# A change to a kernel

A Trainium2 kernel in Tile. Each change is traced through the code before it is run; then its result is given, and at the end why.

## The inputs

From the reference program:

~~~python
D_MODEL = 1024
BATCH = 1
SEQ = 512
DEPTH = 2
CHUNK = 64
QBLK = 128
POOL_WIDTH = D_MODEL
POOL_GROUPS = 4
POOL_GROUP = POOL_WIDTH // POOL_GROUPS
POOL_WINDOWS = (2, 4, 8, 16)
DIFF_QK_DIM = 128
DIFF_V_DIM = 2 * DIFF_QK_DIM
DIFF_HEADS = D_MODEL // DIFF_V_DIM
DIFF_QK_WIDTH = DIFF_HEADS * 2 * DIFF_QK_DIM
DIFF_V_WIDTH = DIFF_HEADS * DIFF_V_DIM
ROT_DIM = DIFF_QK_DIM // 4
ROPE_THETA = 500000.0
N_BRANCHES = 2
IN_WIDTH = POOL_WIDTH + 2 * DIFF_QK_WIDTH + DIFF_V_WIDTH + N_BRANCHES * D_MODEL
FFN_HIDDEN = -(-8 * D_MODEL // (3 * 256)) * 256
NORM_EPS = 1e-6
kernel_name = "hybrid_pool_diffattn_gated_block"
_drawn_inputs = setup_inputs
def setup_inputs(seed: int = 0) -> dict:
    key = jax.random.key(seed)
    ks = jax.random.split(key, 16)
    f32 = jnp.float32
    nrm = lambda k, shp, std: jax.random.normal(k, shp, f32) * std
    return {
        "x": jax.random.normal(ks[0], (BATCH, SEQ, D_MODEL), f32),
        "norm1_g": 1.0 + nrm(ks[1], (DEPTH, D_MODEL), 0.02),
        "w_in": nrm(ks[2], (DEPTH, D_MODEL, IN_WIDTH), D_MODEL ** -0.5),
        "q_norm_g": 1.0 + nrm(ks[3], (DEPTH, DIFF_QK_DIM), 0.02),
        "k_norm_g": 1.0 + nrm(ks[4], (DEPTH, DIFF_QK_DIM), 0.02),
        "lam_q1": nrm(ks[5], (DEPTH, DIFF_QK_DIM), 0.1),
        "lam_k1": nrm(ks[6], (DEPTH, DIFF_QK_DIM), 0.1),
        "lam_q2": nrm(ks[7], (DEPTH, DIFF_QK_DIM), 0.1),
        "lam_k2": nrm(ks[8], (DEPTH, DIFF_QK_DIM), 0.1),
        "subln_g": 1.0 + nrm(ks[9], (DEPTH, DIFF_V_DIM), 0.02),
        "pool_w": nrm(ks[10], (DEPTH, POOL_GROUPS, POOL_GROUP, POOL_GROUP), POOL_GROUP ** -0.5),
        "pool_scale": 1.0 + nrm(ks[11], (DEPTH, POOL_WIDTH), 0.02),
        "w_out": nrm(ks[12], (DEPTH, D_MODEL, D_MODEL), D_MODEL ** -0.5),
        "norm2_g": 1.0 + nrm(ks[13], (DEPTH, D_MODEL), 0.02),
        "w_ffn_in": nrm(ks[14], (DEPTH, D_MODEL, 2 * FFN_HIDDEN), D_MODEL ** -0.5),
        "w_ffn_out": nrm(ks[15], (DEPTH, FFN_HIDDEN, D_MODEL), FFN_HIDDEN ** -0.5),
    }
def setup_inputs(seed=0):
    import zlib
    import numpy as np
    out = dict(_drawn_inputs(seed))
    spreads = {}
    factors = {'q_norm_g': 6.743,
     'k_norm_g': 6.864,
     'lam_k2': 4.866,
     'subln_g': 5.255,
     'pool_scale': 4.975,
     'norm2_g': 3.154}
    for name, (base, spread) in spreads.items():
        noise = np.random.default_rng([zlib.crc32(name.encode()), seed]).standard_normal(out[name].shape)
        drawn = base * np.exp(spread * noise) if base else spread * noise
        out[name] = __import__('jax').numpy.asarray(drawn.astype(out[name].dtype))
    for name, factor in factors.items():
        out[name] = (out[name] * factor).astype(out[name].dtype)
    return out
~~~

## The kernel

This version passes the check below.

~~~python
import heapq
import math
from contextlib import ExitStack
import concourse.bass as bass
import concourse.tile as tile
from concourse import mybir
from concourse.masks import make_identity
from concourse._compat import with_exitstack
F32 = mybir.dt.float32
F32R = mybir.dt.float32r
AF = mybir.ActivationFunctionType
ALU = mybir.AluOpType
AX = mybir.AxisListType
PSUM = bass.MemoryType.PSUM
P = 128
D = 1024
S = 512
L = 2
NT = S // P
KD = D // P
HEADS = 4
QK = 128
VD = 256
CHUNK = 64
ROT = 32
HALF = ROT // 2
THETA = 500000.0
FF = 2816
EPS = 1e-6
WINDOWS = (2, 4, 8, 16)
MASKED = -3.0e38
ROUNDS = ((0, 8), (8, 16), (16, 22))
R_QG, R_KG, R_LAM, R_SG, R_PS = 0, 128, 256, 768, 1024
R_END = 2048
ORDER = (3, 2, 1, 0)
HIDDEN_AT = {0: ("qk", 4), 4: ("v", 2), 6: ("u", 2), 8: ("m", 2), 10: ("qk", 4), 14: ("v", 2), 16: ("u", 2), 18: ("m", 2),
             20: ("qk", 4)}
COLUMN = 1 / 2.4
QK_WAIT, SCORE_WAIT, PROB_WAIT, AV_WAIT, NORM_WAIT, MERGE_WAIT, POOL_WAIT = 6500, 16000, 9000, 3500, 5000, 3500, 7000
def out_heads(i):
    return ORDER[i:i + 1] if i < 2 else ORDER[2:] if i == 3 else ()
def weight_plan():
    plan = []
    def block(name, layer, cols, k0=0, k1=KD):
        for k in range(k0, k1, 2):
            plan.append((name, layer, k, cols))
    def span(*parts):
        return [c for a, n in parts for c in range(a, a + n)]
    def qk(j):
        return span((1024 + 256 * j, 256), (2048 + 256 * j, 256))
    def vg(j):
        return span((3072 + 256 * j, 256), (5120 + 256 * j, 256))
    def ug(j):
        return span((256 * j, 256), (4096 + 256 * j, 256))
    for layer in range(L):
        def first(j):
            block("w_in", layer, qk(j))
            block("w_in", layer, vg(j))
        def second(i):
            block("w_in", layer, ug(ORDER[i]))
            for cb in range(2):
                for j in out_heads(i):
                    block("w_out", layer, span((512 * cb, 512)), 2 * j, 2 * j + 2)
        for i, j in enumerate(ORDER):
            first(j)
            if i:
                second(i - 1)
        second(len(ORDER) - 1)
        def ffn_in(f):
            block("w_ffn_in", layer, span((P * f, 256), (FF + P * f, 256)))
        def ffn_out(f0, f1):
            for cb in range(2):
                block("w_ffn_out", layer, span((512 * cb, 512)), f0, f1)
        for r, (f0, f1) in enumerate(ROUNDS):
            for f in range(f0, f1, 2):
                ffn_in(f)
                if r and f == f0:
                    ffn_out(*ROUNDS[r - 1])
        ffn_out(*ROUNDS[-1])
    return plan
@with_exitstack
def trunk_kernel(
    ctx: ExitStack,
    tc: tile.TileContext,
    x: bass.AP,
    wts: bass.AP,
    pool_w: bass.AP,
    gains: bass.AP,
    rows: bass.AP,
    tables: bass.AP,
    out: bass.AP,
):
    nc = tc.nc
    const = ctx.enter_context(tc.tile_pool(name="const", bufs=1))
    sb = ctx.enter_context(tc.tile_pool(name="sb", bufs=1))
    ps = ctx.enter_context(tc.tile_pool(name="ps", bufs=1, space=PSUM))
    def mm_ps():
        return ps.tile([P, 512], F32, name="mm", tag="mm", bufs=3)
    def s_ps():
        return ps.tile([P, 512], F32, name="sc", tag="sc", bufs=2)
    def tr_ps():
        return ps.tile([P, 512], F32, name="tr", tag="tr", bufs=2)
    oy = ps.tile([P, 2, VD], F32, name="oy", tag="oy")
    turns = [0]
    def o_ps():
        turns[0] += 1
        return oy[:, turns[0] % 2, :]
    res = [sb.tile([P, D], F32, name=f"res{t}", tag=f"res{t}") for t in range(NT)]
    ident = const.tile([P, P], F32, name="ident")
    mhalf = const.tile([P, 4], F32, name="mhalf")
    gain_sb = const.tile([P, L * 2 * KD], F32, name="gain_sb")
    tab = const.tile([P, 2 * NT * ROT + 4 * 16], F32, name="tab")
    cos_t = tab[:, :NT * ROT].rearrange("p (t r) -> p t r", t=NT)
    sin_t = tab[:, NT * ROT:2 * NT * ROT].rearrange("p (t r) -> p t r", t=NT)
    inv_t = tab[:, 2 * NT * ROT:].rearrange("p (j c) -> p j c", j=4)
    qkg = [const.tile([P, 2 * QK], F32, name=f"qkg{i}") for i in range(L)]
    sg = [const.tile([P, VD], F32, name=f"sg{i}") for i in range(L)]
    lams = [sb.tile([P, 2, 2, QK], F32, name="lv", tag="up", bufs=2) for i in range(L)]
    neglam = [const.tile([P, 1], F32, name=f"nl{i}") for i in range(L)]
    def spread(row):
        return row.partition_broadcast(P)
    def lambdas():
        for layer in range(L):
            lam_init = 0.8 - 0.6 * math.exp(-0.3 * layer)
            lv, nl = lams[layer], neglam[layer]
            lp = sb.tile([P, 2, QK], F32, name="lp", tag="qn", bufs=3)
            nc.vector.tensor_mul(lp, lv[:, :, 0, :], lv[:, :, 1, :])
            l2 = const.tile([P, 2], F32, name=f"l2{layer}")
            nc.vector.tensor_reduce(l2, lp, axis=AX.X, op=ALU.add)
            nc.scalar.activation(l2, l2, AF.Exp)
            nc.vector.tensor_sub(nl, l2[:, 1:2], l2[:, 0:1])
            nc.vector.tensor_scalar_add(nl, nl, -lam_init)
    plan = weight_plan()
    at = [0]
    def split(hi, lo, src):
        nc.scalar.copy(hi, src)
        nc.vector.tensor_sub(lo, src, hi.bitcast(F32))
    def split_scaled(hi, lo, src, scale):
        nc.scalar.activation(hi, src, AF.Copy, scale=scale)
        nc.vector.scalar_tensor_tensor(lo, src, scale, hi.bitcast(F32), op0=ALU.mult, op1=ALU.subtract)
    def piece(gain=None):
        i = at[0]
        at[0] += 1
        raw = sb.tile([P, 2, 512], F32, name="raw", tag="raw", bufs=3)
        nc.sync.dma_start(raw.rearrange("p a b -> p (a b)"), wts[i])
        hi = sb.tile([P, 2, 512], F32R, name="whi", tag="whi", bufs=8)
        lo = sb.tile([P, 2, 512], F32R, name="wlo", tag="wlo", bufs=8)
        if gain is None:
            split(hi, lo, raw)
        else:
            for a in range(2):
                split_scaled(hi[:, a, :], lo[:, a, :], raw[:, a, :], gain[:, plan[i][2] + a:plan[i][2] + a + 1])
        return hi, lo
    def wblock(n, gain=None):
        got = []
        for _ in range(n // 2):
            hi, lo = piece(gain)
            got += [(hi[:, a, :], lo[:, a, :]) for a in range(2)]
        return got
    clock = [0.0]
    waiting = []
    count = [0]
    running = [False]
    def later(delay, what):
        heapq.heappush(waiting, (clock[0] + delay, count[0], what))
        count[0] += 1
    def run_due(done=None):
        if running[0]:
            return
        running[0] = True
        while waiting and (waiting[0][0] <= clock[0] if done is None else not done()):
            heapq.heappop(waiting)[2]()
        running[0] = False
        assert done is None or done()
    def product(acc, pairs):
        n = len(pairs)
        for i, ((ah, al), (bh, bl)) in enumerate(pairs):
            run_due()
            nc.tensor.matmul(acc, lhsT=ah, rhs=bl, start=i == 0, stop=False)
            nc.tensor.matmul(acc, lhsT=ah, rhs=bh, start=False, stop=False)
            nc.tensor.matmul(acc, lhsT=al, rhs=bh, start=False, stop=i == n - 1)
            clock[0] += 3 * acc.shape[-1] * COLUMN
    def transpose(dst, src):
        nc.tensor.transpose(dst, src, ident)
        clock[0] += 2 * P * COLUMN
    def rsqrt_mean(ss, n, width, times=(1.0,)):
        r = sb.tile([P, width], F32, name="r", tag="r", bufs=4)
        part = width // len(times)
        for i, f in enumerate(times):
            cs = slice(i * part, (i + 1) * part)
            nc.vector.tensor_scalar(r[:, cs], ss[:, cs], 1.0 / (n * f * f), EPS / (f * f), op0=ALU.mult, op1=ALU.add)
        nc.gpsimd.tensor_tensor(r, r, mhalf[:, :width], op=ALU.pow)
        return r
    def small(name, width=1):
        return sb.tile([P, width], F32, name=name, tag=name, bufs=4)
    ready = set()
    def need(*keys):
        run_due(lambda: all(k in ready for k in keys))
    def normed(key, t, xh, xl):
        xs = sb.tile([P, D], F32, name="xs", tag="mj", bufs=2)
        ss = small("ss")
        nc.scalar.activation(xs, res[t], AF.Square, accum_out=ss)
        r = rsqrt_mean(ss, D, 1)
        nc.vector.tensor_scalar_mul(xs, res[t], r)
        def turn():
            for half in range(2):
                tp = tr_ps()
                for i in range(4):
                    k = half * 4 + i
                    transpose(tp[:, i * P:(i + 1) * P], xs[:, k * P:(k + 1) * P])
                tv = tp.rearrange("p (k c) -> p k c", k=4)
                ks = slice(half * 4, half * 4 + 4)
                split(xh[:, ks, t * P:(t + 1) * P], xl[:, ks, t * P:(t + 1) * P], tv)
            ready.add((key, t))
        later(NORM_WAIT, turn)
    def new_xT():
        xh = sb.tile([P, KD, S], F32R, name="xh", tag="xh")
        xl = sb.tile([P, KD, S], F32R, name="xl", tag="xl")
        return xh, xl
    def pair(name, tag, n):
        return [sb.tile([P, n, S], F32R, name=name + part, tag=tag, bufs=2) for part in "hl"]
    def rotate(qn, t):
        ca = cos_t[:, t, :].unsqueeze(1).broadcast_to([P, 4, ROT])
        m1 = sb.tile([P, 4, ROT], F32, name="m1", tag="m1", bufs=2)
        m2 = sb.tile([P, 4, ROT], F32, name="m2", tag="m2", bufs=2)
        nc.vector.tensor_mul(m1, qn[:, :, :ROT], ca)
        for a in range(2):
            sa = sin_t[:, t, a * HALF:(a + 1) * HALF].unsqueeze(1).broadcast_to([P, 4, HALF])
            b = (1 - a) * HALF
            nc.vector.tensor_mul(m2[:, :, a * HALF:(a + 1) * HALF], qn[:, :, b:b + HALF], sa)
        nc.vector.tensor_add(qn[:, :, :ROT], m1, m2)
    def token(t):
        return slice(t * P, (t + 1) * P)
    nc.scalar.dma_start(res[0], x[token(0), :])
    nc.scalar.dma_start(gain_sb, gains)
    make_identity(nc, ident)
    nc.gpsimd.memset(mhalf, -0.5)
    xh, xl = new_xT()
    normed("x0", 0, xh, xl)
    first = wblock(KD, gain_sb[:, :KD])
    for t in range(1, NT):
        nc.sync.dma_start(res[t], x[token(t), :])
        normed("x0", t, xh, xl)
    nc.sync.dma_start(tab, tables)
    for i in range(L):
        nc.sync.dma_start(qkg[i], spread(rows[i][R_QG:R_QG + 2 * QK]))
        nc.sync.dma_start(sg[i], spread(rows[i][R_SG:R_SG + VD]))
        nc.sync.dma_start(lams[i].rearrange("p a b c -> p (a b c)"), spread(rows[i][R_LAM:R_LAM + 4 * QK]))
    for layer in range(L):
        lam_init = 0.8 - 0.6 * math.exp(-0.3 * layer)
        g1 = gain_sb[:, (2 * layer) * KD:(2 * layer + 1) * KD]
        g2 = gain_sb[:, (2 * layer + 1) * KD:(2 * layer + 2) * KD]
        def x_tok(t):
            return [(xh[:, k, token(t)], xl[:, k, token(t)]) for k in range(KD)]
        def x_all(t0=0, t1=NT):
            return [(xh[:, k, t0 * P:t1 * P], xl[:, k, t0 * P:t1 * P]) for k in range(KD)]
        def cut(pairs, c0, c1):
            return [(h[:, c0:c1], l[:, c0:c1]) for h, l in pairs]
        def attention(j):
            qh, ql = pair("q", "qk", 4)
            vh, vl = pair("v", "v", 2)
            tb = sb.tile([P, NT, VD], F32, name="tb", tag="tb")
            mj = sb.tile([P, NT, VD], F32, name="mj", tag="mj", bufs=2)
            def v_at(v, t):
                return v[:, t // 2, t % 2 * VD:(t % 2 + 1) * VD]
            def turn(t, qn):
                tp = tr_ps()
                for h in range(4):
                    transpose(tp[:, h * P:(h + 1) * P], qn[:, h, :])
                split(qh[:, :, token(t)], ql[:, :, token(t)], tp.rearrange("p (h c) -> p h c", h=4))
                later(SCORE_WAIT, lambda: scores(t))
            def scores(t):
                width = (t + 1) * P
                prob = []
                st = small("st", 2)
                mx = small("mx", 2)
                for c in range(2):
                    sc = s_ps()
                    product(sc[:, :width], [(
                        (qh[:, c, token(t)], ql[:, c, token(t)]), (qh[:, 2 + c, :width], ql[:, 2 + c, :width]))])
                    nc.vector.memset(sc[:CHUNK, width - CHUNK:width], MASKED)
                    nc.vector.tensor_reduce(mx[:, c:c + 1], sc[:, :width], axis=AX.X, op=ALU.max, negate=True)
                    pr = sb.tile([P, S], F32, name="pr", tag=f"pr{c}", bufs=2)
                    nc.scalar.activation(pr[:, :width], sc[:, :width], AF.Exp, bias=mx[:, c:c + 1], accum_out=st[:, c:c + 1])
                    prob.append(pr[:, :width])
                rc = small("rc", 2)
                nc.vector.reciprocal(rc, st)
                nc.vector.tensor_mul(rc[:, 1:2], rc[:, 1:2], neglam[layer])
                nc.vector.tensor_scalar_mul(prob[1], prob[1], rc[:, 1:2])
                nc.vector.scalar_tensor_tensor(prob[0], prob[0], rc[:, 0:1], prob[1], op0=ALU.mult, op1=ALU.add)
                later(PROB_WAIT, lambda: turn_prob(t, prob[0]))
                ready.add((layer, j, "s", t))
            def turn_prob(t, pr):
                tp = tr_ps()
                for k in range(t + 1):
                    transpose(tp[:, token(k)], pr[:, token(k)])
                ah = sb.tile([P, S], F32R, name="ah", tag="ah")
                al = sb.tile([P, S], F32R, name="al", tag="al")
                width = (t + 1) * P
                split(ah[:, :width], al[:, :width], tp[:, :width])
                later(AV_WAIT, lambda: weighted(t, ah, al))
            def weighted(t, ah, al):
                if (layer, j, "v", t) not in ready:
                    later(1000, lambda: weighted(t, ah, al))
                    return
                o = o_ps()
                product(o, [((ah[:, token(k)], al[:, token(k)]), (v_at(vh, k), v_at(vl, k))) for k in range(t + 1)])
                ss = small("sso")
                nc.scalar.activation(mj[:, t, :], o, AF.Square, accum_out=ss)
                r = rsqrt_mean(ss, VD, 1, (1.0 - lam_init,))
                nc.vector.scalar_tensor_tensor(mj[:, t, :], o, r, sg[layer], op0=ALU.mult, op1=ALU.mult)
                nc.vector.scalar_tensor_tensor(mj[:, t, :], tb[:, t, :], 1.0, mj[:, t, :], op0=ALU.add, op1=ALU.mult)
                ready.add((layer, j, "mj", t))
            w = wblock(KD, g1) if layer or j != ORDER[0] else first
            for t in range(NT):
                need((f"x{layer}", t))
                acc = mm_ps()
                product(acc, list(zip(x_tok(t), w)))
                qn = sb.tile([P, 4, QK], F32, name="qn", tag="qn", bufs=3)
                ss = small("ss4", 4)
                for h in range(4):
                    nc.scalar.activation(qn[:, h, :], acc[:, h * QK:(h + 1) * QK], AF.Square, accum_out=ss[:, h:h + 1])
                r = rsqrt_mean(ss, QK, 4, (QK ** -0.5, 1.0))
                for h in range(4):
                    g = qkg[layer][:, h // 2 * QK:(h // 2 + 1) * QK]
                    nc.vector.scalar_tensor_tensor(
                        qn[:, h, :], acc[:, h * QK:(h + 1) * QK], r[:, h:h + 1], g, op0=ALU.mult, op1=ALU.mult)
                rotate(qn, t)
                later(QK_WAIT, lambda t=t, qn=qn: turn(t, qn))
            w = wblock(KD, g1)
            if not layer and j == ORDER[0]:
                lambdas()
            for t in range(NT):
                acc = mm_ps()
                product(acc, list(zip(x_tok(t), w)))
                split(v_at(vh, t), v_at(vl, t), acc[:, :VD])
                nc.scalar.activation(tb[:, t, :], acc[:, VD:], AF.Tanh, scale=0.5)
                ready.add((layer, j, "v", t))
            return mj
        def pool_weights(j):
            raw = sb.tile([P, 2, VD], F32, name="pwr", tag="raw", bufs=3)
            nc.scalar.dma_start(raw.rearrange("p a b -> p (a b)"), pool_w[layer, j])
            sc = sb.tile([P, VD], F32, name="psc", tag="psc")
            nc.scalar.dma_start(sc, spread(rows[layer][R_PS + VD * j:R_PS + VD * (j + 1)]))
            for a in range(2):
                nc.vector.tensor_mul(raw[:, a, :], raw[:, a, :], sc)
            hi = sb.tile([P, 2, VD], F32R, name="pwh", tag="pwh")
            lo = sb.tile([P, 2, VD], F32R, name="pwl", tag="pwl")
            split(hi, lo, raw)
            return [(hi[:, a, :], lo[:, a, :]) for a in range(2)]
        def windowed(j, c, acc, uh, ul):
            window = WINDOWS[j]
            up = sb.tile([P, 16 + S], F32, name="up", tag="up", bufs=2)
            nc.vector.memset(up[:, :16], 0.0)
            nc.scalar.copy(up[:, 16:], acc)
            prev, step, n = up, 1, 0
            while step < window:
                cur = sb.tile([P, 16 + S], F32, name="us", tag=f"us{n % 2}")
                nc.vector.memset(cur[:, :16], 0.0)
                nc.vector.tensor_add(cur[:, 16:], prev[:, 16:], prev[:, 16 - step:16 + S - step])
                prev, step, n = cur, step * 2, n + 1
            head = sb.tile([P, 16], F32, name="head", tag="head", bufs=2)
            nc.vector.tensor_mul(head, prev[:, 16:32], inv_t[:, j, :])
            nc.vector.scalar_tensor_tensor(
                prev[:, 32:], prev[:, 32:], 1.0 / window, up[:, 32:], op0=ALU.mult, op1=ALU.subtract)
            nc.vector.tensor_sub(prev[:, 16:32], head, up[:, 16:32])
            split(uh[:, c, :], ul[:, c, :], prev[:, 16:])
        def merged(j, mj, mh, ml):
            w = wblock(KD, g1)
            pw = pool_weights(j)
            uh, ul = pair("u", "u", 2)
            for c in range(2):
                acc = mm_ps()
                product(acc, list(zip(cut(w, c * P, (c + 1) * P), x_all())))
                windowed(j, c, acc, uh, ul)
            def mix(t, ta):
                if (layer, j, "mj", t) not in ready:
                    later(1000, lambda: mix(t, ta))
                    return
                y = o_ps()
                product(y, [((uh[:, a, token(t)], ul[:, a, token(t)]), pw[a]) for a in range(2)])
                nc.vector.scalar_tensor_tensor(ta, ta, 1.0, y, op0=ALU.add, op1=ALU.mult)
                nc.vector.tensor_add(ta, ta, mj[:, t, :])
                later(MERGE_WAIT, lambda: turn(t, ta))
            def turn(t, ta):
                tp = tr_ps()
                for a in range(2):
                    transpose(tp[:, a * P:(a + 1) * P], ta[:, a * P:(a + 1) * P])
                split_scaled(mh[:, :2, token(t)], ml[:, :2, token(t)], tp[:, :VD].rearrange("p (a c) -> p a c", a=2), 0.5)
                ready.add((layer, j, "m", t))
            start = clock[0] + POOL_WAIT
            for t in range(NT):
                acc = mm_ps()
                product(acc[:, :VD], list(zip(x_tok(t), cut(w, VD, 2 * VD))))
                ta = sb.tile([P, VD], F32, name="ta", tag="ta", bufs=4)
                nc.scalar.activation(ta, acc[:, :VD], AF.Tanh, scale=0.5)
                later(max(start - clock[0], 0), lambda t=t, ta=ta: mix(t, ta))
        def add_out(pairs, t, cb):
            acc = mm_ps()
            product(acc, pairs)
            cs = slice(cb * 512, (cb + 1) * 512)
            nc.vector.tensor_add(res[t][:, cs], acc, res[t][:, cs])
        def project_out(heads, ms, last):
            nonlocal xh, xl
            w = [wblock(2 * len(heads)) for cb in range(2)]
            if last:
                xh, xl = new_xT()
            for t in range(NT):
                need(*((layer, j, "m", t) for j in heads))
                for cb in range(2):
                    add_out([((mh[:, a, token(t)], ml[:, a, token(t)]), w[cb][2 * i + a])
                             for i, (mh, ml) in enumerate(ms) for a in range(2)], t, cb)
                if last:
                    normed(f"h{layer}", t, xh, xl)
        ms, mjs = {}, {}
        def second(i):
            j = ORDER[i]
            if i == 2:
                need(*((layer, ORDER[3], "s", t) for t in range(NT)))
                ms[j] = pair("m", "qk", 4)
            else:
                ms[j] = pair("m", "m", 2)
            merged(j, mjs[j], *ms[j])
            heads = out_heads(i)
            if heads:
                project_out(heads, [ms[j] for j in heads], i == 3)
        for i, j in enumerate(ORDER):
            if i:
                need(*((layer, ORDER[i - 1], "mj", t) for t in range(NT)))
            mjs[j] = attention(j)
            if i:
                second(i - 1)
        second(3)
        hidden = {}
        def swiglu(f, gate, up):
            th = sb.tile([P, S], F32, name="th", tag=f"pr{f % 2}", bufs=2)
            nc.scalar.activation(th, gate, AF.Tanh, scale=0.5)
            nc.vector.scalar_tensor_tensor(th, th, 1.0, gate, op0=ALU.add, op1=ALU.mult)
            nc.vector.scalar_tensor_tensor(th, th, 0.5, up, op0=ALU.mult, op1=ALU.mult)
            split(*hidden[f], th)
        def ffn_in(f0):
            w = wblock(KD, g2)
            if f0 in HIDDEN_AT:
                tag, n = HIDDEN_AT[f0]
                hh, hl = pair("f", tag, n)
                for i in range(n):
                    hidden[f0 + i] = (hh[:, i, :], hl[:, i, :])
            if f0 == 0:
                accs = [mm_ps(), mm_ps(), s_ps(), s_ps()]
                for h in range(2):
                    need(*((f"h{layer}", t) for t in range(2 * h, 2 * h + 2)))
                    for i in range(4):
                        c = (i % 2) * 2 + i // 2
                        product(accs[i][:, h * VD:(h + 1) * VD],
                                list(zip(cut(w, c * P, (c + 1) * P), x_all(2 * h, 2 * h + 2))))
                for i in range(2):
                    swiglu(i, accs[2 * i], accs[2 * i + 1])
                return
            for i in range(2):
                gate, up = mm_ps(), mm_ps()
                for acc, c in ((gate, i), (up, 2 + i)):
                    product(acc, list(zip(cut(w, c * P, (c + 1) * P), x_all())))
                swiglu(f0 + i, gate, up)
        def ffn_out(f0, f1, last):
            nonlocal xh, xl
            for cb in range(2):
                w = wblock(f1 - f0)
                if last and cb and layer + 1 < L:
                    xh, xl = new_xT()
                for t in range(NT):
                    add_out([((hidden[f][0][:, token(t)], hidden[f][1][:, token(t)]), w[f - f0]) for f in range(f0, f1)], t, cb)
                    if last and layer == L - 1:
                        cs = slice(cb * 512, (cb + 1) * 512)
                        nc.scalar.dma_start(out[token(t), cs], res[t][:, cs])
                    elif last and cb:
                        normed(f"x{layer + 1}", t, xh, xl)
        for r, (f0, f1) in enumerate(ROUNDS):
            for f in range(f0, f1, 2):
                ffn_in(f)
                if r and f == f0:
                    ffn_out(*ROUNDS[r - 1], False)
        ffn_out(*ROUNDS[-1], True)
    assert at[0] == len(plan) and not waiting
def constants():
    import numpy as np
    f = np.float32
    pos = np.arange(S, dtype=f)
    inv_freq = np.power(f(THETA), -np.arange(0, ROT, 2, dtype=f) / f(ROT)).astype(f)
    ang = pos[:, None] * inv_freq[None, :]
    cos, sin = np.cos(ang).astype(f), np.sin(ang).astype(f)
    def by_token(a):
        return a.reshape(NT, P, ROT).transpose(1, 0, 2).reshape(P, NT * ROT)
    a = by_token(np.concatenate([cos, cos], 1))
    b = by_token(np.concatenate([-sin, sin], 1))
    c = np.stack([f(1) / np.minimum(np.arange(16, dtype=f) + f(1), f(w)) for w in WINDOWS])
    c = np.broadcast_to(c.reshape(1, -1), (P, 64))
    return np.ascontiguousarray(np.concatenate([a, b, c], 1).astype(f))
def kernel(**inputs):
    import numpy as np
    import concourse.bacc as bacc
    from concourse.bass_utils import run_bass_kernel_spmd
    given = {k: np.asarray(v) for k, v in inputs.items()}
    plan = weight_plan()
    wts = np.empty((len(plan), P, 2, 512), np.float32)
    for i, (name, layer, k, cols) in enumerate(plan):
        part = given[name][layer][k * P:(k + 2) * P, cols]
        wts[i] = part.reshape(2, P, 512).transpose(1, 0, 2)
    pool_w = given["pool_w"].reshape(L, 4, 2, P, VD).transpose(0, 1, 3, 2, 4)
    gains = np.stack([given["norm1_g"], given["norm2_g"]], 1).reshape(L * 2 * KD, P).T
    rows = np.concatenate(
        [given[n] for n in ("q_norm_g", "k_norm_g", "lam_q1", "lam_k1", "lam_q2", "lam_k2", "subln_g", "pool_scale")], 1)
    arrays = {
        "in_x": given["x"].reshape(S, D),
        "in_wts": wts.reshape(len(plan), P, 1024),
        "in_pool_w": pool_w.reshape(L, 4, P, 2 * VD),
        "in_gains": gains,
        "in_rows": rows,
        "in_tables": constants(),
    }
    arrays = {k: np.ascontiguousarray(v) for k, v in arrays.items()}
    nc = bacc.Bacc("TRN2", target_bir_lowering=False, num_devices=1, dynamic_dma_scratch_size=1024)
    args = [nc.dram_tensor(k, v.shape, mybir.dt.from_np(v.dtype), kind="ExternalInput").ap() for k, v in arrays.items()]
    args.append(nc.dram_tensor("out_0", (S, D), F32, kind="ExternalOutput").ap())
    with tile.TileContext(nc) as tc:
        trunk_kernel(tc, *args)
    r = run_bass_kernel_spmd(nc, [arrays], core_ids=[0])
    return r.results[0]["out_0"].reshape(1, S, D)
~~~

## The check

Each version is built for the chip and then run in the instruction-level simulator with its race detector on. The run must end, and the outputs must be finite and agree with the reference within bounds. A version can fail by a data race, a semaphore race, a deadlock, NaN or inf, wrong values, a read of memory that it has not written, or a refusal by the build. The simulator fills memory that was never written with NaN and refuses most reads of bytes that still belong to an earlier tile. Tile gives a tile its slot at its first write; tiles of one tag take their slots in the order in which the code first writes them, while other ready work may be reordered; a deadlock over slots is found when the kernel is built.

## Change 1, to the kernel above

~~~diff
--- before.py
+++ after.py
@@ -36,6 +36,7 @@
 HIDDEN_AT = {0: ("qk", 4), 4: ("v", 2), 6: ("u", 2), 8: ("m", 2), 10: ("qk", 4), 14: ("v", 2), 16: ("u", 2), 18: ("m", 2),
              20: ("qk", 4)}
 COLUMN = 1 / 2.4
+WARM = 2
 QK_WAIT, SCORE_WAIT, PROB_WAIT, AV_WAIT, NORM_WAIT, MERGE_WAIT, POOL_WAIT = 6500, 16000, 9000, 3500, 5000, 3500, 7000
 def out_heads(i):
     return ORDER[i:i + 1] if i < 2 else ORDER[2:] if i == 3 else ()
@@ -108,7 +109,6 @@
     res = [sb.tile([P, D], F32, name=f"res{t}", tag=f"res{t}") for t in range(NT)]
     ident = const.tile([P, P], F32, name="ident")
     mhalf = const.tile([P, 4], F32, name="mhalf")
-    gain_sb = const.tile([P, L * 2 * KD], F32, name="gain_sb")
     tab = const.tile([P, 2 * NT * ROT + 4 * 16], F32, name="tab")
     cos_t = tab[:, :NT * ROT].rearrange("p (t r) -> p t r", t=NT)
     sin_t = tab[:, NT * ROT:2 * NT * ROT].rearrange("p (t r) -> p t r", t=NT)
@@ -135,28 +135,21 @@
     def split(hi, lo, src):
         nc.scalar.copy(hi, src)
         nc.vector.tensor_sub(lo, src, hi.bitcast(F32))
-    def split_scaled(hi, lo, src, scale):
-        nc.scalar.activation(hi, src, AF.Copy, scale=scale)
-        nc.vector.scalar_tensor_tensor(lo, src, scale, hi.bitcast(F32), op0=ALU.mult, op1=ALU.subtract)
-    def piece(gain=None):
+    def split_half(hi, lo, src):
+        nc.scalar.activation(hi, src, AF.Copy, scale=0.5)
+        nc.vector.scalar_tensor_tensor(lo, src, 0.5, hi.bitcast(F32), op0=ALU.mult, op1=ALU.subtract)
+    def piece(raw=None):
         i = at[0]
         at[0] += 1
-        raw = sb.tile([P, 2, 512], F32, name="raw", tag="raw", bufs=3)
+        if raw is None:
+            raw = sb.tile([P, 2, 512], F32, name="raw", tag="raw", bufs=3)
         nc.sync.dma_start(raw.rearrange("p a b -> p (a b)"), wts[i])
         hi = sb.tile([P, 2, 512], F32R, name="whi", tag="whi", bufs=8)
         lo = sb.tile([P, 2, 512], F32R, name="wlo", tag="wlo", bufs=8)
-        if gain is None:
-            split(hi, lo, raw)
-        else:
-            for a in range(2):
-                split_scaled(hi[:, a, :], lo[:, a, :], raw[:, a, :], gain[:, plan[i][2] + a:plan[i][2] + a + 1])
-        return hi, lo
-    def wblock(n, gain=None):
-        got = []
-        for _ in range(n // 2):
-            hi, lo = piece(gain)
-            got += [(hi[:, a, :], lo[:, a, :]) for a in range(2)]
-        return got
+        split(hi, lo, raw)
+        return [(hi[:, a, :], lo[:, a, :]) for a in range(2)]
+    def wblock(n):
+        return [pair for _ in range(n // 2) for pair in piece()]
     clock = [0.0]
     waiting = []
     count = [0]
@@ -196,12 +189,18 @@
     ready = set()
     def need(*keys):
         run_due(lambda: all(k in ready for k in keys))
-    def normed(key, t, xh, xl):
+    def gain_row(i):
+        g = sb.tile([P, D], F32, name="g", tag="tb")
+        nc.sync.dma_start(g, spread(gains[i]))
+        return [g[:, h * 512:(h + 1) * 512] for h in range(2)]
+    def normed(key, t, xh, xl, g):
         xs = sb.tile([P, D], F32, name="xs", tag="mj", bufs=2)
         ss = small("ss")
         nc.scalar.activation(xs, res[t], AF.Square, accum_out=ss)
         r = rsqrt_mean(ss, D, 1)
-        nc.vector.tensor_scalar_mul(xs, res[t], r)
+        for half in range(2):
+            cs = slice(half * 512, (half + 1) * 512)
+            nc.vector.scalar_tensor_tensor(xs[:, cs], res[t][:, cs], r, g[half], op0=ALU.mult, op1=ALU.mult)
         def turn():
             for half in range(2):
                 tp = tr_ps()
@@ -232,15 +231,31 @@
     def token(t):
         return slice(t * P, (t + 1) * P)
     nc.scalar.dma_start(res[0], x[token(0), :])
-    nc.scalar.dma_start(gain_sb, gains)
+    ones = const.tile([1, P], F32, name="ones")
+    row = sb.tile([1, D], F32, name="row", tag="tb")
+    nc.sync.dma_start(row, gains[0:1])
     make_identity(nc, ident)
     nc.gpsimd.memset(mhalf, -0.5)
+    nc.vector.memset(ones, 1.0)
+    warm = sb.tile([P, S], F32, name="warm", tag="pr0", bufs=2)
+    nc.vector.memset(warm, 0.0)
+    warmed = tr_ps()
+    for _ in range(WARM):
+        nc.tensor.matmul(warmed, lhsT=warm[:, :P], rhs=warm, start=True, stop=True)
+    g = [s_ps(), s_ps()]
+    for h in range(2):
+        nc.tensor.matmul(g[h], lhsT=ones, rhs=row[:, h * 512:(h + 1) * 512], start=True, stop=True)
     xh, xl = new_xT()
-    normed("x0", 0, xh, xl)
-    first = wblock(KD, gain_sb[:, :KD])
-    for t in range(1, NT):
-        nc.sync.dma_start(res[t], x[token(t), :])
-        normed("x0", t, xh, xl)
+    normed("x0", 0, xh, xl, g)
+    raws = [sb.tile([P, 4, 512], F32, name="raw4", tag="qk", bufs=2) for _ in range(2)]
+    first = []
+    for i in range(4):
+        first += piece(raws[i // 2][:, i % 2 * 2:(i % 2 + 1) * 2, :])
+        if i >= 2:
+            nc.sync.dma_start(res[i - 1], x[token(i - 1), :])
+            normed("x0", i - 1, xh, xl, g)
+    nc.sync.dma_start(res[3], x[token(3), :])
+    normed("x0", 3, xh, xl, g)
     nc.sync.dma_start(tab, tables)
     for i in range(L):
         nc.sync.dma_start(qkg[i], spread(rows[i][R_QG:R_QG + 2 * QK]))
@@ -248,8 +263,6 @@
         nc.sync.dma_start(lams[i].rearrange("p a b c -> p (a b c)"), spread(rows[i][R_LAM:R_LAM + 4 * QK]))
     for layer in range(L):
         lam_init = 0.8 - 0.6 * math.exp(-0.3 * layer)
-        g1 = gain_sb[:, (2 * layer) * KD:(2 * layer + 1) * KD]
-        g2 = gain_sb[:, (2 * layer + 1) * KD:(2 * layer + 2) * KD]
         def x_tok(t):
             return [(xh[:, k, token(t)], xl[:, k, token(t)]) for k in range(KD)]
         def x_all(t0=0, t1=NT):
@@ -311,7 +324,7 @@
                 nc.vector.scalar_tensor_tensor(mj[:, t, :], o, r, sg[layer], op0=ALU.mult, op1=ALU.mult)
                 nc.vector.scalar_tensor_tensor(mj[:, t, :], tb[:, t, :], 1.0, mj[:, t, :], op0=ALU.add, op1=ALU.mult)
                 ready.add((layer, j, "mj", t))
-            w = wblock(KD, g1) if layer or j != ORDER[0] else first
+            w = wblock(KD) if layer or j != ORDER[0] else first
             for t in range(NT):
                 need((f"x{layer}", t))
                 acc = mm_ps()
@@ -327,7 +340,7 @@
                         qn[:, h, :], acc[:, h * QK:(h + 1) * QK], r[:, h:h + 1], g, op0=ALU.mult, op1=ALU.mult)
                 rotate(qn, t)
                 later(QK_WAIT, lambda t=t, qn=qn: turn(t, qn))
-            w = wblock(KD, g1)
+            w = wblock(KD)
             if not layer and j == ORDER[0]:
                 lambdas()
             for t in range(NT):
@@ -366,7 +379,7 @@
             nc.vector.tensor_sub(prev[:, 16:32], head, up[:, 16:32])
             split(uh[:, c, :], ul[:, c, :], prev[:, 16:])
         def merged(j, mj, mh, ml):
-            w = wblock(KD, g1)
+            w = wblock(KD)
             pw = pool_weights(j)
             uh, ul = pair("u", "u", 2)
             for c in range(2):
@@ -386,7 +399,7 @@
                 tp = tr_ps()
                 for a in range(2):
                     transpose(tp[:, a * P:(a + 1) * P], ta[:, a * P:(a + 1) * P])
-                split_scaled(mh[:, :2, token(t)], ml[:, :2, token(t)], tp[:, :VD].rearrange("p (a c) -> p a c", a=2), 0.5)
+                split_half(mh[:, :2, token(t)], ml[:, :2, token(t)], tp[:, :VD].rearrange("p (a c) -> p a c", a=2))
                 ready.add((layer, j, "m", t))
             start = clock[0] + POOL_WAIT
             for t in range(NT):
@@ -405,13 +418,14 @@
             w = [wblock(2 * len(heads)) for cb in range(2)]
             if last:
                 xh, xl = new_xT()
+                g = gain_row(2 * layer + 1)
             for t in range(NT):
                 need(*((layer, j, "m", t) for j in heads))
                 for cb in range(2):
                     add_out([((mh[:, a, token(t)], ml[:, a, token(t)]), w[cb][2 * i + a])
                              for i, (mh, ml) in enumerate(ms) for a in range(2)], t, cb)
                 if last:
-                    normed(f"h{layer}", t, xh, xl)
+                    normed(f"h{layer}", t, xh, xl, g)
         ms, mjs = {}, {}
         def second(i):
             j = ORDER[i]
@@ -439,7 +453,7 @@
             nc.vector.scalar_tensor_tensor(th, th, 0.5, up, op0=ALU.mult, op1=ALU.mult)
             split(*hidden[f], th)
         def ffn_in(f0):
-            w = wblock(KD, g2)
+            w = wblock(KD)
             if f0 in HIDDEN_AT:
                 tag, n = HIDDEN_AT[f0]
                 hh, hl = pair("f", tag, n)
@@ -467,13 +481,14 @@
                 w = wblock(f1 - f0)
                 if last and cb and layer + 1 < L:
                     xh, xl = new_xT()
+                    g = gain_row(2 * layer + 2)
                 for t in range(NT):
                     add_out([((hidden[f][0][:, token(t)], hidden[f][1][:, token(t)]), w[f - f0]) for f in range(f0, f1)], t, cb)
                     if last and layer == L - 1:
                         cs = slice(cb * 512, (cb + 1) * 512)
                         nc.scalar.dma_start(out[token(t), cs], res[t][:, cs])
                     elif last and cb:
-                        normed(f"x{layer + 1}", t, xh, xl)
+                        normed(f"x{layer + 1}", t, xh, xl, g)
         for r, (f0, f1) in enumerate(ROUNDS):
             for f in range(f0, f1, 2):
                 ffn_in(f)
@@ -506,7 +521,7 @@
         part = given[name][layer][k * P:(k + 2) * P, cols]
         wts[i] = part.reshape(2, P, 512).transpose(1, 0, 2)
     pool_w = given["pool_w"].reshape(L, 4, 2, P, VD).transpose(0, 1, 3, 2, 4)
-    gains = np.stack([given["norm1_g"], given["norm2_g"]], 1).reshape(L * 2 * KD, P).T
+    gains = np.stack([given["norm1_g"], given["norm2_g"]], 1).reshape(L * 2, D)
     rows = np.concatenate(
         [given[n] for n in ("q_norm_g", "k_norm_g", "lam_q1", "lam_k1", "lam_q2", "lam_k2", "subln_g", "pool_scale")], 1)
     arrays = {
~~~

### Trace

1. The hunks in order.
 - `WARM = 2` is a new constant.
 - `gain_sb` (128 B per partition) goes.
 - `split_scaled` becomes `split_half`; `piece` and `wblock` lose the gain, and `piece` may be handed a `raw`.
 - `gain_row` is new: a [P, 1024] F32 tile in tag `tb`. `normed` takes `g` and multiplies in two halves.
 - The prologue adds `ones` [1,128], `row` [1,1024] in tag `tb`, `warm` in `pr0`, `warmed` in `tr`, `g` as two `sc` banks, and `raws`, two tiles in tag `qk`. `first` is now built from four `piece` calls, with the loads of `res[1..3]` interleaved.
 - `project_out` and `ffn_out` call `gain_row`; the `wblock` call sites drop `g1`/`g2`.
 - The host's `gains` becomes (4, 1024).

2. Is the arithmetic the same? Before, weight row k was scaled by the gain of model dimension k; now `xs = res * r * g` scales that same dimension of the activation. Every user of `xh`/`xl` (qk, v with gate, u with gate, ffn_in) had a gained block before. `w_out` and `w_ffn_out` had none and still have none. No use is scaled twice or left out.

3. Row indices. `np.stack([norm1, norm2], 1)` is [2,2,1024], reshaped to rows n1L0, n2L0, n1L1, n2L1. The prologue reads `gains[0:1]`, n1L0. `gain_row(2 * layer + 1)` gives rows 1 and 3, norm2. `gain_row(2 * layer + 2)` runs only under `layer + 1 < L`, so with layer 0: row 2, n1L1. `spread(gains[i])` takes a 1-D row of 1024, the same form as `spread(rows[i][...])`. All indices are in bounds.

4. Names. In `ffn_out`, `g` is bound at `last and cb and layer + 1 < L`; `normed` is reached by `elif last and cb` when layer is not the last, the same condition. In `project_out` both uses sit under `last`. The `g = qkg[...]` in `attention` is local to that function. The comprehension variable `pair` in `wblock` does not leak over the function `pair`. Nothing is unbound.

5. The broadcast matmul. `lhsT=ones` is [1,128], `rhs=row[:, h*512:(h+1)*512]` is [1,512]; the output is [128,512] fp32, one 2 KiB bank. `ones` is written by `nc.vector.memset(ones, 1.0)` and `row` by its DMA, both before the matmul in the code. K is 1, so every output partition is 1.0 times the gain. `start=True` overwrites, so stale accumulate bits do not enter; the Trainium skill's PSUM page states that `first_mm` clears the bank's bits and overwrites. Both operands are plain F32 and start at partition 0.

6. Is PSUM legal as `in1` of the new multiply? `scalar_tensor_tensor(xs[:, cs], res[t][:, cs], r, g[half], ...)` has `res` and `r` in SBUF, one tensor in PSUM, output in SBUF. The same PSUM page allows a VectorE instruction one PSUM tensor input; this has exactly one. With `gain_row`, all operands are SBUF tiles starting at partition 0, so no quadrants differ.

7. The `sc` slots. `g` fills both `sc` buffers. The readers are `normed("x0", t, ...)` for t = 0..3, all written before `attention(3)`. The first `s_ps()` of `scores` comes later and waits for those reads. Those reads need only `res`, `r` and `g`, none of which depends on a score. No cycle.

8. The warm matmuls. `warm` is cleared over [P,512], then two matmuls write `warmed`, each start and stop, both on TensorE in queue order. Nobody reads `warmed`; its `tr` slot is freed after the second. `warm` is 2048 B, the size of the `pr0` slots. No unwritten byte is read.

9. `raws` in tag `qk`: 4*512*4 = 8192 B, equal to `pair("q", "qk", 4)`, two buffers. Trips: i=0 writes `raws[0][:, 0:2]`, i=1 `[:, 2:4]`, i=2 `raws[1][:, 0:2]`, i=3 `[:, 2:4]`. Each is 1024 contiguous elements, matching `wts[i]`, and `split` reads exactly those. `first` gets 2 pairs per call, 8 in all, as `KD` requires; `whi`/`wlo` hold 4 of 8. `qh` and `ql` are first written in `turn`, after the splits in code order, and the splits wait on nothing from `qh`. Plan order is kept: four calls, indices 0..3.

10. Are all tokens loaded? i=2 loads `res[1]`, i=3 loads `res[2]`, then `res[3]`; `res[0]` comes by the scalar queue. The `mj` tag has two buffers and four `xs` tiles, so the third waits for the transposes of the first, which are written later by `need`. That dependence is not closed by history but by content: turn 0 needs `xs` 0, `ident`, a `tr` bank and `xh`; none waits for `xs` 2. In `tr`, code order is `warmed`, then turns 0 to 3, so no later tile blocks turn 0.

11. The `tb` tag, one buffer of 4096 B: `row`, then `tb` for heads 3,2,1,0, then `g` for h0, `g` for x1, then the layer-1 tiles. `row` is freed by the two matmuls. Suspicion: could `gain_row` in `project_out` be written before `weighted` of head 0 has read `tb`, with `normed` then waiting on a later reader?
 With T the start of head 0's qk products, t=3 ends near T+20480 (24 matmuls of 213 each, four times). Its delays 6500, 16000, 9000, 3500 put `weighted(3)` near T+55500. `attention` itself runs to T+40960, `merged(1)` adds about 20480 and `merged(0)` another 20480, so `gain_row` comes near T+82000. `product` calls `run_due()` on every pair, so `weighted(3)` is already written; `need(... "s" ...)` only advances it.

12. Could the sync queue still close a cycle? The gain DMA waits for `weighted`'s reads of `tb`; those need `vh`, `ah`, `oy`, `sg`, no later sync load. The loads that queue behind it, ffn weights first, feed nothing that `tb`'s release needs. For x1, the prior holder is the h0 gain, whose four `normed` readers precede the whole FFN. Layer 1's `tb` is first written after the x1 `normed` readers. Closed.

13. Space. The sb pool sums to: res 16384, up 4224, qn 6144, raw 12288, whi+wlo 65536, r 64, mj 8192, xh+xl 32768, qk 16384, v 8192, m1+m2 2048, tb 4096, pr 8192, ah+al 4096, psc 1024, pwh+pwl 4096, u 8192, us 4224, head 128, ta 4096, m 8192, small ones 192; 218752 B. Const before: 5928 without `gain_sb`, 6056 with it. After: 5928 + 512 = 6440. The total is 225192 B against 229376 - 1024 = 228352; 3160 B remain. Rounding the few tiny slots to 32 B adds under 1 KiB. It fits. PSUM tags are unchanged at 3+2+2+1 banks.

14. `split_half` is the old scaled split with 0.5 for the `m` turn, values identical. Its other former caller is now the plain `split`, which other weight blocks already took.

15. Weighing: no fault was found. The riskiest new access is the gain DMA into the single `tb` slot while `weighted` may still read it; the delay counts and `run_due()` in `product` put every such read ahead of it, and its release needs no later sync load. The forecast is that the version passes.

Verdict before the run: it passes the check (chance of passing: 88 in 100).

### Result

The version passed the check.

## Why change 1 passed

A near version was refused by the build:

~~~text
ValueError: Not enough space for pool "sb" with 214.25 kb per partition, max_allocated=0 in MemoryType.SB. There was 212.4375 kb per partition left
  Pool allocated at kernel.py:96
  line 539, in kernel: trunk_kernel(tc, *args)
~~~

From that version to this one:

~~~diff
--- before.py
+++ after.py
@@ -232,9 +232,10 @@
         return slice(t * P, (t + 1) * P)
     nc.scalar.dma_start(res[0], x[token(0), :])
-    row = const.tile([1, P + D], F32, name="row")
-    nc.sync.dma_start(row[:, P:], gains[0:1])
+    ones = const.tile([1, P], F32, name="ones")
+    row = sb.tile([1, D], F32, name="row", tag="tb")
+    nc.sync.dma_start(row, gains[0:1])
     make_identity(nc, ident)
     nc.gpsimd.memset(mhalf, -0.5)
-    nc.vector.memset(row[:, :P], 1.0)
+    nc.vector.memset(ones, 1.0)
     warm = sb.tile([P, S], F32, name="warm", tag="pr0", bufs=2)
     nc.vector.memset(warm, 0.0)
@@ -244,5 +245,5 @@
     g = [s_ps(), s_ps()]
     for h in range(2):
-        nc.tensor.matmul(g[h], lhsT=row[:, :P], rhs=row[:, P + h * 512:P + (h + 1) * 512], start=True, stop=True)
+        nc.tensor.matmul(g[h], lhsT=ones, rhs=row[:, h * 512:(h + 1) * 512], start=True, stop=True)
     xh, xl = new_xT()
     normed("x0", 0, xh, xl, g)
~~~

The tightest place is SBUF space, and the line that keeps it legal is `row = sb.tile([1, D], F32, name="row", tag="tb")`. A tile of one partition still costs its bytes on all 128.

The near version held `row = const.tile([1, P + D], ...)`: (128 + 1024) × 4 = 4608 B of its own in pool "const". The message says "sb" needs 214.25 kb (219392 B) with 212.4375 kb (217536 B) left, 1856 B short.

Of those bytes, the version here keeps only `ones`, 512 B, in "const". The 4096 B row goes into the one `tb` slot, which `tb` [P, 4, 256] already sizes at 4096 B, so "sb" stays 219392 B. What is left becomes 217536 + 4096 = 221632 B, 2240 B to spare.

Sharing the slot is safe: `row` is read only by the two matmuls into `g[h]`, and the first `tb` activation comes later in the code. The later `gain_row` tiles take the same slot after its earlier readers are written.

The deciding rule is the message's: the padded pool must fit what is left.

The trace in hindsight. The forecast was right. Step 13 decided it: its 218752 B becomes the message's 219392 B once the r, ss, ss4, st, mx, sso and rc slots are padded to 32 B (640 B more). Its allowance "under 1 KiB" holds; its unpadded 3160 B spare is really 2240 B.

Step 7 is false in "Those reads need only `res`, `r` and `g`": the multiplies also write `xs`, and the third and fourth wait for an `mj` slot, as step 10 says. Those slots wait for transposes, not scores, so its end holds.

Step 15 ranks the gain DMA first; the near run shows space was tighter. The pass settles the `tb` and `sc` slot doubts for the build and simulator; a chip run is not run.

To carry over. When a small one-partition tile is added to a nearly full SBUF, count its free-dimension bytes on every partition with padded slots, and check whether it takes its own slot or shares a tag already that large whose earlier and later users are ordered.
